# A change to a kernel

A Trainium2 kernel in Tile for eight cores. Each change is traced through the code before it is run; then its result is given, and at the end why.

## The inputs

From the reference program:

~~~python
D_MODEL = 1024
BATCH = 1
SEQ = 256
DEPTH = 2
HEAD_DIM = 64
ATT_WIDTH = D_MODEL // 2
ATT_HEADS = ATT_WIDTH // HEAD_DIM
SG_WIDTH = D_MODEL // 4
SG_GROUPS = 4
SG_GROUP_DIM = SG_WIDTH // SG_GROUPS
CONV_WIDTH = D_MODEL // 4
MIX_WIDTH = ATT_WIDTH + SG_WIDTH + CONV_WIDTH
Q_OFF = 0
K_OFF = Q_OFF + ATT_WIDTH
V_OFF = K_OFF + ATT_WIDTH
SGU_OFF = V_OFF + ATT_WIDTH
SGV_OFF = SGU_OFF + SG_WIDTH
CA_OFF = SGV_OFF + SG_WIDTH
CG_OFF = CA_OFF + CONV_WIDTH
IN_COLS = CG_OFF + CONV_WIDTH
MOBA_BLOCK = 256
MOBA_TOPK = 3
Q_CHUNK = 128
SG_CHUNK = 128
CONV_TAPS = 31
ROPE_THETA = 10000.0
N_EXPERTS = 16
N_EXPERT_GROUPS = 4
EXPERTS_PER_GROUP = N_EXPERTS // N_EXPERT_GROUPS
TOP_K = 2
D_EXPERT = D_MODEL // 2
LN_EPS = 1e-5
NEG = -1e30
DEEPNORM_ALPHA = (2.0 * DEPTH) ** 0.25
DEEPNORM_BETA = (8.0 * DEPTH) ** -0.25
kernel_name = "hymba_moba_gmlp_conformer_grouped_moe"
_drawn_inputs = setup_float32
def setup_float32(seed: int = 0) -> dict:
    key = jax.random.key(0)
    ks = jax.random.split(key, 24)
    f32 = jnp.float32
    nrm = lambda k, shape, sc: jax.random.normal(k, shape, f32) * sc
    gain = lambda k, shape: 1.0 + 0.02 * jax.random.normal(k, shape, f32)
    return {
        "x": jax.random.normal(ks[0], (BATCH, SEQ, D_MODEL), f32),
        "ln_in_g": gain(ks[1], (D_MODEL,)),
        "ln_in_b": nrm(ks[2], (D_MODEL,), 0.02),
        "w_in": nrm(ks[3], (DEPTH, D_MODEL, IN_COLS), D_MODEL ** -0.5),
        "w_out": nrm(ks[4], (DEPTH, MIX_WIDTH, D_MODEL), MIX_WIDTH ** -0.5 * DEEPNORM_BETA),
        "sg_ln_g": gain(ks[5], (DEPTH, SG_WIDTH)),
        "sg_ln_b": nrm(ks[6], (DEPTH, SG_WIDTH), 0.02),
        "sg_w": nrm(ks[7], (DEPTH, SG_GROUPS, SG_CHUNK, SG_CHUNK), SG_CHUNK ** -0.5),
        "sg_b": gain(ks[8], (DEPTH, SG_GROUPS, SG_CHUNK)),
        "conv_w": nrm(ks[9], (DEPTH, CONV_TAPS, CONV_WIDTH), CONV_TAPS ** -0.5),
        "conv_b": nrm(ks[10], (DEPTH, CONV_WIDTH), 0.02),
        "conv_ln_g": gain(ks[11], (DEPTH, CONV_WIDTH)),
        "conv_ln_b": nrm(ks[12], (DEPTH, CONV_WIDTH), 0.02),
        "ln_mix_g": gain(ks[13], (DEPTH, D_MODEL)),
        "ln_mix_b": nrm(ks[14], (DEPTH, D_MODEL), 0.02),
        "w_router": nrm(ks[15], (D_MODEL, N_EXPERTS), D_MODEL ** -0.5),
        "router_bias": nrm(ks[16], (N_EXPERTS,), 0.01),
        "w_gate": nrm(ks[17], (DEPTH, N_EXPERTS, D_MODEL, D_EXPERT), D_MODEL ** -0.5),
        "w_up": nrm(ks[18], (DEPTH, N_EXPERTS, D_MODEL, D_EXPERT), D_MODEL ** -0.5),
        "w_down": nrm(ks[19], (DEPTH, N_EXPERTS, D_EXPERT, D_MODEL), D_EXPERT ** -0.5 * DEEPNORM_BETA),
        "ln_ffn_g": gain(ks[20], (DEPTH, D_MODEL)),
        "ln_ffn_b": nrm(ks[21], (DEPTH, D_MODEL), 0.02),
    }
def setup_float32(seed=0):
    import zlib
    import numpy as np
    out = dict(_drawn_inputs(seed))
    spreads = {}
    factors = {'sg_ln_g': 14.596,
     'sg_ln_b': 17.202,
     'sg_b': 4.627,
     'conv_b': 3.012,
     'conv_ln_g': 4.413,
     'conv_ln_b': 8.0}
    for name, (base, spread) in spreads.items():
        noise = np.random.default_rng([zlib.crc32(name.encode()), seed]).standard_normal(out[name].shape)
        drawn = base * np.exp(spread * noise) if base else spread * noise
        out[name] = __import__('jax').numpy.asarray(drawn.astype(out[name].dtype))
    for name, factor in factors.items():
        out[name] = (out[name] * factor).astype(out[name].dtype)
    return out
def setup_inputs():
    return {k: jnp.asarray(v).astype(jnp.bfloat16) for k, v in setup_float32(0).items()}
~~~

## The kernel

This version passes the check below. Parts that the changes do not touch are left out, as marked.

~~~python
import numpy as np
import ml_dtypes
from concourse import mybir
import concourse.bass as bass
BF = mybir.dt.bfloat16
F32 = mybir.dt.float32
I32 = mybir.dt.int32
ALU = mybir.AluOpType
ACTF = mybir.ActivationFunctionType
AX = mybir.AxisListType
GROUPS = [list(range(8))]
ALL = ("core_a", "core_b", "hbm")
ALPHA = float((2.0 * 2) ** 0.25)
# ... lines 14 to 24 left out
def _consts():
    bf = ml_dtypes.bfloat16
    ident = np.eye(128, dtype=np.float32)
# ... lines 28 to 32 left out
    cb = np.concatenate([ident, ones / 1024.0, ones / 256.0, ones, cmask, tri, iota], axis=1).astype(bf)
# ... lines 34 to 39 left out
    rope = np.concatenate(
        [np.concatenate([c64 * 0.125, c64], 0), np.concatenate([s64 * 0.125, s64], 0)], axis=1
    ).astype(np.float32)
    pid, t, hf, c, r, p = np.ogrid[:8, :32, :2, :2, :4, :16]
    m = (c == pid // 4) & (32 * r + 16 * hf + p <= 32 * (pid % 4) + t)
    return cb, rope, m.reshape(256, 256).astype(np.float32).astype(bf)
def kernel(tc, ins, outs):
# ... lines 47 to 51 left out
    pid = nc.partition_id()
    with (
        tc.sbuf_pool(name="cst", bufs=1) as cp,
        tc.sbuf_pool(name="wts", bufs=1) as wp,
        tc.sbuf_pool(name="act", bufs=1) as ap,
        tc.sbuf_pool(name="tmp", bufs=1) as tp,
        tc.psum_pool(name="ps", bufs=8) as pp,
        tc.manual_schedule(engines={mybir.EngineType.Activation, mybir.EngineType.PE, mybir.EngineType.DVE, mybir.EngineType.Pool}),
    ):
        V, S, G, T = nc.vector, nc.scalar, nc.gpsimd, nc.tensor
        def ps(shape, dt=F32):
            return pp.tile(shape, dt, name="ps", tag="ps")
        DEP = mybir.DependencyInfo(mybir.DependencyClass.Sync, mybir.DependencyReason.DATA)
        def load(out, in_, after=None):
            d = nc.sync.dma_start(out=out, in_=in_)
# ... lines 67 to 73 stand in the diff
        ident, o1024, o256, ones, cmask, tri, iota = (cb[:, i * 128 : (i + 1) * 128] for i in range(7))
        pa0 = cp.tile([16, 128], BF, name="pa0")
        load(pa0[0:8, :], ins["ln_in_g"][:].rearrange("(r c) -> r c", c=128))
        load(pa0[8:16, :], ins["ln_in_b"][:].rearrange("(r c) -> r c", c=128))
        pb = cp.tile([124, 128], BF, name="pb")
        locs = {}
        def load_loc(l, parts, after=None):
            if l not in locs:
                locs[l] = wp.tile([128, 8, 1024], BF, name=f"loc{l}", tag="loc")
            w = ins["w_in"][l].rearrange("(k p) c -> p k c", p=128)
            for i in parts:
                load(locs[l][:, :, i * 256 : (i + 1) * 256], w[:, :, 1536 + i * 256 : 1792 + i * 256], after)
        def load_qkv(l, after=None):
            w = ins["w_in"][l].rearrange("(k p) c -> p k c", p=128)
            qk = wp.tile([128, 8, 2, 64], BF, name=f"qk{l}", tag="qk")
            load(qk[:, :, 0, :], w[:, :, bass.ds(pid * 64, 64)], after)
            load(qk[:, :, 1, :], w[:, :, bass.ds(pid * 64 + 512, 64)], after)
            qs = wp.tile([128, 8, 2, 64], BF, name=f"qs{l}", tag="qs")
            v = wp.tile([128, 8, 2, 64], BF, name=f"wv{l}", tag="wv")
            load(v[:, :, 0, :], w[:, :, bass.ds(pid * 64 + 1024, 64)], after)
# ... lines 94 to 100 left out
        def load_out(l, parts, after=None):
            if l not in wos:
                wos[l] = wp.tile([128, 8, 1024], BF, name=f"wo{l}", tag="wo")
            w = ins["w_out"][l].rearrange("(k p) c -> p k c", p=128)
# ... lines 105 to 119 stand in the diff
        paC = cp.tile([64, 128], BF, name="paC")
        rw = cp.tile([1, 272], BF, name="rw")
        wr_b = cp.tile([128, 8, 16], BF, name="wr_b")
        sgw = ap.tile([32, 2, 4, 128], BF, name="sgw", tag="fr1")
        tril = cp.tile([32, 256], BF, name="tril")
        rope = cp.tile([128, 2, 256], F32, name="rope")
        off = {}
        r = 0
        for n in ("sg_ln_g", "sg_ln_b", "conv_ln_g", "conv_ln_b", "conv_b", "ln_mix_g", "ln_mix_b", "ln_ffn_g", "ln_ffn_b"):
            off[n] = r
            r += 16 if n.startswith("ln") else 4
        nrow = r
        def load_rows(names, tr):
            for n in names:
                m = 16 if n.startswith("ln") else 4
                o = off[n]
                t_, o = (paA, o) if o < 20 else (paC, o - 20)
                dst = t_[o : o + m, :]
# ... lines 138 to 145 left out
        def bcast(apx, n):
            return apx.unsqueeze(1).to_broadcast([128, n, apx.shape[-1]])
        class Norm:
# ... lines 149 to 158 left out
            def sums(self):
                self.st = ps([128, 64])
                for k in range(self.n):
                    T.matmul(self.st[:], self.o, self.zz[:, k].rearrange("p a t -> p (a t)"), start=(k == 0), stop=(k == self.n - 1))
            def rstd(self):
                self.var = tp.tile([128, 32], F32, name=f"var{self.nm}")
                S.activation(self.var[:], self.st[:, 0:32], ACTF.Square)
                V.tensor_tensor(self.var[:], self.st[:, 32:64], self.var[:], op=ALU.subtract)
                S.activation(self.var[:], self.var[:], ACTF.Ln, bias=epst[:, self.eps : self.eps + 1])
                S.activation(self.var[:], self.var[:], ACTF.Exp, scale=-0.5)
            def center(self):
                self.d = tp.tile([128, self.n, 32], F32, name=f"d{self.nm}")
                V.tensor_tensor(self.d[:], self.z, bcast(self.st[:, 0:32], self.n), op=ALU.subtract)
                V.tensor_tensor(self.d[:], self.d[:], self.g, op=ALU.mult)
            def scale(self):
# ... lines 174 to 187 stand in the diff
        def diag_pool(dg, l, h, begin, end):
            for j in range(begin, end, 4):
                m = min(4, end - j)
                G.tensor_tensor(
                    dg[:, h, j : j + m, :],
                    ident.unsqueeze(1).to_broadcast([128, m, 128]),
                    taps(l, h)[:, j : j + m].unsqueeze(2).to_broadcast([128, m, 128]),
                    op=ALU.mult,
                )
        def diag_dve(dg, l, h, begin):
# ... lines 198 to 203 stand in the diff
            T.transpose(tx[:, k, :], x_sb[:, k * 128 : (k + 1) * 128], ident[0:32, 0:32])
        h_own = ap.tile([128, 8, 32], F32, name="h_own0", tag="h_own")
        hb = ap.tile([128, 8, 32], BF, name="hb0", tag="hb")
        xz = ap.tile([128, 8, 32], F32, name="xz", tag="z")
        V.tensor_copy(xz[:], tx[:])
        ln = Norm(xz[:], 8, o1024, (pT0[:, 0:8], pT0[:, 8:16]), "8")
        ln.squares()
        t = ps([128, 16], BF)
        T.transpose(t[:], pa0[:], ident[0:16, 0:16])
        V.tensor_copy(pT0[:], t[:])
# ... lines 214 to 219 stand in the diff
        ln.center()
        ln.scale()
        gate = ln.shift(hb[:])
        ln.shift(h_own[:])
        S.preload_act_table_set("exp_and_others")
        pT = cp.tile([128, 84], F32, name="pT")
        wrg = cp.tile([128, 2, 8, 16], F32, name="wrg")
        gwb = cp.tile([32, 4, 16], F32, name="gwb")
        rbias = cp.tile([32, 16], F32, name="rbias")
        wsT = cp.tile([128, 2, 4, 2, 32], BF, name="wsT")
        nident = cp.tile([32, 32], F32, name="nident")
        def prm(name, l, n=8):
            return pT[:, off[name] + n * l : off[name] + n * l + n]
        def prepare_rows(pa, o, n):
# ... lines 234 to 240 stand in the diff
                for c in range(2):
                    o = h * 128 + c * 64
                    G.tensor_tensor(
                        sgm[:, :, o : o + 64].rearrange("t a (r p) -> t a r p", p=16),
                        sgv[:, :, h],
                        tril[:, o : o + 64].rearrange("t (r p) -> t r p", p=16).unsqueeze(1).to_broadcast([32, 8, 4, 16]),
                        op=ALU.mult,
                    )
        def mixer_rows():
            t = ps([128, 16, 32], BF)
            for a in range(8):
                for h in range(2):
                    T.transpose(t[:, a * 2 + h, :], sgm[:, a, h * 128 : (h + 1) * 128], ident[0:32, 0:32])
            S.activation(wsT[:], t[:].rearrange("p (l g h) t -> p l g h t", l=2, g=4), ACTF.Copy)
        wsum = cp.tile([128, 4, 16], F32, name="wsum")
        onef = cp.tile([128, 32], F32, name="onef")
        def prepare_router():
            wrx = tp.tile([128, 8, 16], F32, name="wrx")
            for l in range(2):
                V.tensor_tensor(wrg[:, l], wr_b[:], prm("ln_mix_g", l).unsqueeze(2).to_broadcast([128, 8, 16]), op=ALU.mult)
                V.tensor_tensor(wrx[:], wr_b[:], prm("ln_mix_b", l).unsqueeze(2).to_broadcast([128, 8, 16]), op=ALU.mult)
                V.tensor_reduce(wsum[:, l, :], wrg[:, l].rearrange("p k e -> p e k"), axis=AX.X, op=ALU.add)
                V.tensor_reduce(wsum[:, 2 + l, :], wrx[:].rearrange("p k e -> p e k"), axis=AX.X, op=ALU.add)
        def router_rows():
            t = ps([32, 80])
# ... lines 266 to 283 stand in the diff
            S.activation(hl[:, :, 0, :], h_own[:], ACTF.Copy)
            V.tensor_tensor(hl[:, :, 1, :], h_own[:], hb[:], op=ALU.subtract)
            if l == 0:
                G.memset(gr[:, 0], 0.0)
                diag_pool(diag, 0, 0, 8, 24)
                diag_dve(diag, 0, 1, 15)
            def own_cols(base, n):
                p = ps([128, n, 2, 32])
                for m in range(n):
                    for k in range(8):
                        T.matmul(p[:, m].rearrange("p a t -> p (a t)"), loc[:, k, base + m * 128 : base + (m + 1) * 128], hl[:, k].rearrange("p a t -> p (a t)"), start=(k == 0), stop=(k == 7))
                return p
            def join(nm, p, n):
                o = ap.tile([128, n, 32], F32, name=nm, tag=nm)
                V.tensor_copy(o[:], p[:, :, 1, :])
                V.tensor_tensor(o[:], o[:], p[:, :, 0, :], op=ALU.add)
                return o
            def gelu_poly(o, x):
                V.tensor_scalar(o[:], o[:], 0.044715, 1.0, op0=ALU.mult, op1=ALU.add)
# ... lines 303 to 308 stand in the diff
            vv = join("vv", pvv, 2)
# ... lines 310 to 326 stand in the diff
            G.tensor_copy(gw[:, :, :, 32:64], gs_[:])
            if l == 0:
                diag_pool(diag, 0, 1, 0, 15)
                G.memset(onef[:], 1.0)
                G.tensor_scalar(nident[:], ident[0:32, 0:32], -1.0, None, op0=ALU.mult)
                prepare_mixer()
                arrange_qkv(qkv, V.tensor_copy)
# ... lines 334 to 343 stand in the diff
            lnv.squares()
            if l == 0:
# ... lines 346 to 352 stand in the diff
            V.tensor_tensor(kT[:], rt[64:128, 0, :], rt[64:128, 1, :], op=ALU.add)
# ... lines 354 to 361 stand in the diff
            V.tensor_copy(gw[:, :, :, 0:32], gr[:, bass.ds(pid, 1)].rearrange("p o a b t -> p (o a) b t"))
            lnv.center()
            lnv.scale()
            sc = ps([128, 384])
            T.matmul(sc[:, 0:128], ident, cmask, start=True, stop=False)
            T.matmul(sc[:, 0:128], qT[:, 0:128], kT[:, 0:128], start=False, stop=True)
            T.matmul(sc[:, 256:384], ident, cmask, start=True, stop=False)
            T.matmul(sc[:, 256:384], qT[:, 128:256], kT[:, 128:256], start=False, stop=True)
            T.matmul(sc[:, 128:256], qT[:, 128:256], kT[:, 0:128], start=True, stop=True)
            nm = tp.tile([128, 2], F32, name="nm")
            V.tensor_reduce(nm[:, 0:1], sc[:, 0:128], axis=AX.X, op=ALU.max, negate=True)
            V.tensor_reduce(nm[:, 1:2], sc[:, 128:384], axis=AX.X, op=ALU.max, negate=True)
            vn = ap.tile([128, 2, 32], F32, name="vn", tag="vn")
            lnv.shift(vn[:])
            vhl = ap.tile([128, 2, 2, 32], BF, name="vhl", tag="vhl")
            split(vhl[:, 0], vhl[:, 1], vn[:])
            cv = ps([128, 2, 2, 32])
            def conv(h, begin=0, end=31):
                for j in range(begin, end):
                    T.matmul(cv[:, h], diag[:, h, j, :], gw[:, h, :, 2 + j : 34 + j], start=(j == 0), stop=(j == 30))
            conv(0)
# ... lines 383 to 389 stand in the diff
            vtp = ps([32, 2, 256], BF)
            for a in range(2):
# ... lines 392 to 436 stand in the diff
            lnc = Norm(zc[:], 2, o256, (prm("conv_ln_g", l, 2), prm("conv_ln_b", l, 2)), "c")
            lnc.squares()
            lnc.sums()
            if l == 0:
                puu = own_cols(0, 2)
                mixer_rows()
                diag = wp.tile([128, 2, 31, 128], BF, name="dg1", tag="dg")
                diag_pool(diag, 1, 0, 0, 31)
            uu = join("uu", puu, 2)
            gsu = ap.tile([128, 2, 32], F32, name="gsu", tag="gsu")
            V.tensor_tensor(gsu[:], uu[:], uu[:], op=ALU.mult)
            gelu_poly(gsu, uu)
            lnc.rstd()
            S.activation(gsu[:], gsu[:], ACTF.Exp, scale=-2.0 * C_GELU)
            pm = [ps([128, 32]) for _ in range(2)]
            for g in range(4):
                o = pm[g // 2][(g % 2) * 64 : (g % 2) * 64 + 64, :]
# ... lines 454 to 459 stand in the diff
            hc = ap.tile([128, 2, 32], F32, name="hc", tag="hc")
            lnc.shift(hc[:])
            V.tensor_scalar(gsu[:], gsu[:], 1.0, None, op0=ALU.add)
            V.reciprocal(gsu[:], gsu[:])
            th = ap.tile([128, 2, 32], F32, name="th", tag="th")
            S.activation(th[:], hc[:], ACTF.Exp, scale=-1.0)
            V.tensor_scalar(th[:], th[:], 1.0, None, op0=ALU.add)
            V.reciprocal(th[:], th[:])
            V.tensor_tensor(gsu[:], gsu[:], uu[:], op=ALU.mult)
            V.tensor_tensor(th[:], th[:], hc[:], op=ALU.mult)
            ysf = ap.tile([128, 2, 32], F32, name="ysf", tag="ysf")
            for h in range(2):
                V.tensor_tensor(ysf[:, h, :], pm[h][:], gsu[:, h, :], op=ALU.mult)
            split(yh[:, 2:4, 0, :], yh[:, 2:4, 1, :], th[:])
# ... lines 474 to 476 left out
            wo = wos[l]
# ... lines 478 to 488 left out
            for i in range(4):
                for d in range(8):
                    T.matmul(mx[:, d, 0, :], wo[:, i, d * 128 : (d + 1) * 128], yt[:, i, :], start=False, stop=(i == 3 and d == 7), skip_group_check=True)
# ... lines 492 to 495 left out
            V.scalar_tensor_tensor(z[:], h_own[:], ALPHA, mx[:, :, 0, :], op0=ALU.mult, op1=ALU.add)
            V.tensor_tensor(z[:], z[:], mx[:, :, 1, :], op=ALU.add)
            h_mid = ap.tile([128, 8, 32], F32, name="h_mid", tag="h_mid")
            hmb = ap.tile([128, 8, 32], BF, name="hmb", tag="hb")
            ln = Norm(z[:], 8, o1024, (prm("ln_mix_g", l), prm("ln_mix_b", l)), "8")
            ln.squares()
            ln.sums()
# ... lines 503 to 536 stand in the diff
            V.tensor_tensor(pr6[:, :, 0:2], b4[:, :, 0:2], b4[:, :, 2:4], op=ALU.add)
            V.tensor_tensor(pr6[:, :, 2:4], b22[:, :, :, 0], b22[:, :, :, 1], op=ALU.add)
            V.tensor_tensor(pr6[:, :, 4:5], b4[:, :, 0:1], b4[:, :, 3:4], op=ALU.add)
            V.tensor_tensor(pr6[:, :, 5:6], b4[:, :, 1:2], b4[:, :, 2:3], op=ALU.add)
            gs = tp.tile([32, 4], F32, name="gs")
            V.tensor_reduce(gs[:], pr6[:], axis=AX.X, op=ALU.max)
            gm = tp.tile([32, 1], F32, name="gm")
            V.tensor_reduce(gm[:], gs[:], axis=AX.X, op=ALU.max)
            pen = tp.tile([32, 4], F32, name="pen")
            V.tensor_scalar(pen[:], gs[:], gm[:], -1e9, op0=ALU.is_lt, op1=ALU.mult)
            mb = tp.tile([32, 16], F32, name="mb")
            V.tensor_tensor(mb[:].rearrange("p (g e) -> p g e", e=4), b4, pen[:].unsqueeze(2).to_broadcast([32, 4, 4]), op=ALU.add)
            m8 = tp.tile([32, 8], F32, name="m8")
# ... lines 550 to 569 stand in the diff
            V.tensor_copy(gsel[:], gall)
            pp_ = ps([128, 2, 2])
            T.matmul(pp_[:].rearrange("p c e -> p (c e)"), tri, mk[:].rearrange("p c e -> p (c e)"), start=True, stop=False, skip_group_check=True)
            T.matmul(pp_[:, 1, :], ones, mk[:, 0, :], start=False, stop=True, skip_group_check=True)
            pos = tp.tile([128, 4], F32, name="pos")
            V.scalar_tensor_tensor(pos[:], pp_[:].rearrange("p c e -> p (c e)"), 1.0, mk[:].rearrange("p c e -> p (c e)"), op0=ALU.add, op1=ALU.mult)
            pcnt = ps([1, 2])
            T.matmul(pcnt[:], ones[:, 0:1], mk[:, 0, :], start=True, stop=False)
            T.matmul(pcnt[:], ones[:, 0:1], mk[:, 1, :], start=False, stop=True)
            cnt = tp.tile([1, 1], I32, name="cnt")
            def gather(p):
                ps_ = pos
                if p:
                    ps_ = tp.tile([128, 4], F32, name="posp")
                    V.tensor_scalar(ps_[:], pos[:], -64.0 * p, None, op0=ALU.add)
                Sl = ap.tile([128, 2, 2, 64], BF, name="Sl", tag=f"Sl{min(p, 1)}")
                V.tensor_tensor(
                    Sl[:].rearrange("p c e s -> p (c e) s"),
                    iota[:, 0:64].unsqueeze(1).to_broadcast([128, 4, 64]),
                    ps_[:].unsqueeze(2).to_broadcast([128, 4, 64]),
# ... lines 590 to 594 left out
                for hf in range(2):
                    pX = ps([128, 4, 128])
                    for k in range(4):
                        for c in range(2):
                            T.matmul(pX[:, k, :], Ht[:, c, (hf * 4 + k) * 128 : (hf * 4 + k + 1) * 128], Sl[:, c].rearrange("p e s -> p (e s)"), start=(c == 0), stop=(c == 1))
                    if hf == 0:
                        V.tensor_copy(X[:, 0:4, :], pX[:])
# ... lines 602 to 608 stand in the diff
                    Sl, X = first if p == 0 else gather(p)
                    acts = ap.tile([128, 2, 4, 64], BF, name="acts", tag="acts")
                    Sg = ap.tile([128, 2, 2, 64], BF, name="Sg", tag="Sg")
                    V.tensor_tensor(
                        Sg[:].rearrange("p c e s -> p (c e) s"),
                        Sl[:].rearrange("p c e s -> p (c e) s"),
                        gsel[:].rearrange("p c e -> p (c e)").unsqueeze(2).to_broadcast([128, 4, 64]),
                        op=ALU.mult,
                    )
                    for e in range(2):
                        pg, pu = (ps([128, 4, 64]) for _ in range(2))
                        for q_, w_ in ((pg, moe[(l, "g", e)]), (pu, moe[(l, "u", e)])):
                            for m in range(4):
                                for k in range(8):
                                    T.matmul(q_[:, m, :], w_[:, k, m * 128 : (m + 1) * 128], X[:, k, e * 64 : (e + 1) * 64], start=(k == 0), stop=(k == 7))
                        tt = tp.tile([128, 4, 64], F32, name="tt")
                        S.activation(tt[:], pg[:], ACTF.Tanh, scale=0.5)
                        V.scalar_tensor_tensor(tt[:], tt[:], 1.0, pg[:], op0=ALU.add, op1=ALU.mult)
                        V.tensor_tensor(acts[:, e], tt[:], pu[:], op=ALU.mult)
                    if p == npass - 1:
                        S.preload_act_table_set("natural_log_exp_and_others")
                    SgT = ap.tile([128, 256], BF, name="SgT", tag="SgT")
                    pst = ps([128, 2, 128], BF)
                    for c in range(2):
# ... lines 633 to 647 stand in the diff
                        for i in range(2):
                            dd = j * 2 + i
# ... lines 650 to 659 stand in the diff
            with tc.If(nmax <= 64) as few:
                experts(1, first)
            with few.Else():
                with tc.If(nmax <= 128) as some:
# ... lines 664 to 701 stand in the diff
~~~

## The check

Each version is built for the chip and then run in the instruction-level simulator with its race detector on. The run must end, and the outputs must be finite and agree with the reference within bounds. A version can fail by a data race, a semaphore race, a deadlock, NaN or inf, wrong values, a read of memory that it has not written, or a refusal by the build. The simulator fills memory that was never written with NaN and refuses most reads of bytes that still belong to an earlier tile. Tile gives a tile its slot at its first write; tiles of one tag take their slots in the order in which the code first writes them, while other ready work may be reordered; a deadlock over slots is found when the kernel is built. The race detector takes semaphore waits and drains, with what follows from them, as order. Queue order serves between TensorE's matmuls and transposes, except in the row-tile case below; on another engine it does not order a compute instruction's write after an earlier compute instruction's read, whatever the distance. It also counts as data races, when nothing orders them, two engines on one PSUM bank and 32-partition quadrant, reads included; two matmuls from different row tiles of one tiling mode into one bank and quadrant; and two Pool instructions in which different Q7 cores both read or both write the same 16 partitions, the cores being counted from each operand's start partition. A wait on an engine's compute instruction covers its earlier compute instructions. Most reads of SBUF or PSUM bytes last written under another tensor's name are refused, padding included.

## Change 1, to the kernel above

~~~diff
--- before.py
+++ after.py
@@ -67,7 +67,7 @@
             if after is not None:
                 tc.add_manual_dep(d.ins, after.ins.name, DEP, reason="load behind send")
             return d
-        x_sb = ap.tile([32, 1024], BF, name="x_sb", tag="ot")
+        x_sb = ap.tile([32, 1024], BF, name="x_sb", tag="htm")
         load(x_sb[:], ins["x"][0])
         cb = cp.tile([128, 896], BF, name="cb")
         load(cb[:], cb_d[:, :])
@@ -105,15 +105,16 @@
             for i in parts:
                 load(wos[l][:, 2 * i : 2 * i + 2, :], w[:, 2 * i : 2 * i + 2, :], after)
         moe = {}
-        def load_exp(l, nm, e, after=None):
+        def load_exp(l, nm, e, after=None, parts=(0, 1)):
             key = {"g": "w_gate", "u": "w_up", "d": "w_down"}[nm]
             shp = [128, 4, 1024] if nm == "d" else [128, 8, 512]
-            w = wp.tile(shp, BF, name=f"w{nm}{l}{e}", tag=f"wd{e}" if nm == "d" else f"w{nm}{l}{e}")
+            if (l, nm, e) not in moe:
+                moe[(l, nm, e)] = wp.tile(shp, BF, name=f"w{nm}{l}{e}", tag=f"wd{e}" if nm == "d" else f"w{nm}{l}{e}")
+            w = moe[(l, nm, e)]
             src = ins[key][l, e].rearrange("(k p) f -> p k f", p=128)
             n = shp[1] // 2
-            for i in range(2):
+            for i in parts:
                 load(w[:, i * n : (i + 1) * n, :], src[:, i * n : (i + 1) * n, :], after)
-            moe[(l, nm, e)] = w
         load(pb[:], ins["conv_w"][:, :, :].flatten().rearrange("(r c) -> r c", c=128))
         load_loc(0, (2, 3, 1))
         paA = cp.tile([20, 128], BF, name="paA")
@@ -174,14 +175,25 @@
                 return V.tensor_tensor(self.d[:], self.d[:], bcast(self.var[:], self.n), op=ALU.mult)
             def shift(self, out, eng=None):
                 return (eng or V).tensor_tensor(out, self.d[:], self.b, op=ALU.add)
+        def open_coll(stream, dst):
+            ctx = tc.collective(replica_groups=GROUPS, shared_outs=[dst[:]], sems=1, stream=stream)
+            return ctx, ctx.__enter__(), dst
+        def send(opened, dst_ap, src_ap, **kw):
+            ctx, cc, dst = opened
+            inc = cc.remote_dma_broadcast_einops(dst_ap, src_ap, remote_sem=cc.sems[0], **kw)
+            cc.wait_inc(cc.sems[0], inc, acquire=[dst[:]])
+            last = cc.last_trigger
+            ctx.__exit__(None, None, None)
+            return last
         def coll(stream, dst, dst_ap, src_ap, **kw):
-            with tc.collective(replica_groups=GROUPS, shared_outs=[dst[:]], sems=1, stream=stream) as cc:
-                inc = cc.remote_dma_broadcast_einops(dst_ap, src_ap, remote_sem=cc.sems[0], **kw)
-                cc.wait_inc(cc.sems[0], inc, acquire=[dst[:]])
-                return cc.last_trigger
+            return send(open_coll(stream, dst), dst_ap, src_ap, **kw)
+        def warm(n):
+            w = ps([128, 512])
+            for _ in range(n):
+                T.matmul(w[:], ident, cb[:, 0:512], start=True, stop=True)
         def split(dst_hi, dst_lo, src):
             V.tensor_copy(dst_hi, src)
-            V.tensor_tensor(dst_lo, src, dst_hi, op=ALU.subtract)
+            return V.tensor_tensor(dst_lo, src, dst_hi, op=ALU.subtract)
         cwT = cp.tile([128, 124], F32, name="cwT")
         def taps(l, h):
             return cwT[:, l * 62 : (l + 1) * 62].rearrange("p (j h) -> p h j", h=2)[:, h]
@@ -198,6 +210,10 @@
             for j in range(begin, 31):
                 V.tensor_scalar(dg[:, h, j, :], ident, taps(l, h)[:, j : j + 1], None, op0=ALU.mult)
         diag = wp.tile([128, 2, 31, 128], BF, name="dg0", tag="dg")
+        Hp = cp.tile([128, 8, 8, 32], BF, name="Hp")
+        opened = open_coll("Hp", Hp)
+        pidw = cp.tile([1, 1], BF, name="pidw")
+        V.tensor_copy(pidw[:], cb[0:1, bass.ds(pid, 1)])
         pT0 = cp.tile([128, 16], F32, name="pT0")
         tx = ps([128, 8, 32], BF)
         for k in range(8):
@@ -214,6 +230,7 @@
         t = ps([128, 124], BF)
         T.transpose(t[:], pb[:], ident[0:124, 0:124])
         ln.sums()
+        warm(6)
         V.tensor_scalar(cwT[:], t[:], 0.5, None, op0=ALU.mult)
         diag_pool(diag, 0, 0, 0, 8)
         ln.rstd()
@@ -234,7 +251,7 @@
             t = ps([128, 64], BF)
             T.transpose(t[:, 0:n], pa[:], ident[0:n, 0:n])
             V.tensor_copy(pT[:, o : o + n], t[:, 0:n])
-        sgm = ap.tile([32, 8, 256], BF, name="sgm", tag="fs")
+        sgm = ap.tile([32, 8, 256], BF, name="sgm", tag="rt")
         def prepare_mixer():
             sgv = sgw[:].rearrange("t l g (r h p) -> t (l g) h r p", h=2, p=16)
             for h in range(2):
@@ -266,18 +283,17 @@
             T.matmul(t[:, 0:64], onef[:], wsum[:].rearrange("p a e -> p (a e)"), start=True, stop=True)
             T.matmul(t[:, 64:80], ones[0:1, 0:32], rw[:, 0:16], start=True, stop=True)
             V.tensor_copy(gwb[:].rearrange("p a e -> p (a e)"), t[:, 0:64])
-            V.tensor_scalar(rbias[:], t[:, 64:80], 0.5, None, op0=ALU.add)
-        Hp = cp.tile([128, 8, 8, 32], BF, name="Hp")
+            V.tensor_copy(rbias[:], t[:, 64:80])
         gr = cp.tile([128, 9, 2, 2, 32], BF, name="gr")
-        def gather_h(hb):
-            return coll("Hp", Hp, Hp[:].rearrange("p r k t -> p r (k t)"), hb[:].rearrange("p k t -> p (k t)"), repeat="R p f -> S p R f")
+        def gather_h(opened, hb):
+            return send(opened, Hp[:].rearrange("p r k t -> p r (k t)"), hb[:].rearrange("p k t -> p (k t)"), repeat="R p f -> S p R f")
         for l in range(2):
-            gather_h(hb)
+            gather_h(opened, hb)
             if l == 0:
                 qkv = load_qkv(0, gate)
                 load(rope[:], rope_d[:, :].rearrange("p (a t) -> p a t", a=2), gate)
             else:
-                load_out(1, (1,), gate)
+                load_out(1, (3,), gate)
             qk, qs, wv = qkv
             loc = locs[l]
             hl = ap.tile([128, 8, 2, 32], BF, name="hl", tag="hl")
@@ -303,6 +319,8 @@
                 V.tensor_tensor(o[:], o[:], x[:], op=ALU.mult)
             pga = own_cols(512, 4)
             pvv = own_cols(256, 2)
+            if l == 1:
+                puu = own_cols(0, 2)
             ga_ = join("ga_", pga, 4)
             tg = ap.tile([128, 2, 32], F32, name="tg", tag="tg")
             S.activation(tg[:], ga_[:, 2:4, :], ACTF.Tanh, scale=0.5)
@@ -310,17 +328,16 @@
             gsv = ap.tile([128, 2, 32], F32, name="gsv", tag="gsv")
             S.activation(gsv[:], vv[:], ACTF.Square)
             glu = ap.tile([128, 2, 32], F32, name="glu", tag="glu")
-            gate = V.scalar_tensor_tensor(glu[:], tg[:], 1.0, ga_[:, 0:2, :], op0=ALU.add, op1=ALU.mult)
+            V.scalar_tensor_tensor(glu[:], tg[:], 1.0, ga_[:, 0:2, :], op0=ALU.add, op1=ALU.mult)
             gs_ = ap.tile([128, 2, 2, 32], BF, name="gs_", tag="gs_")
-            split(gs_[:, :, 0, :], gs_[:, :, 1, :], glu[:])
+            gate = split(gs_[:, :, 0, :], gs_[:, :, 1, :], glu[:])
             coll("gr", gr, gr[:, 1:9].rearrange("p r a b t -> p r (a b t)"), gs_[:].rearrange("p a b t -> p (a b t)"), repeat="R p f -> S p R f")
             if l == 0:
                 load_loc(0, (0,), gate)
                 load_out(0, (2, 3), gate)
                 load(rw[:, 16:272], ins["sg_b"][:, :, :].flatten().unsqueeze(0), gate)
             else:
-                load_exp(1, "g", 0, gate)
-                load_exp(1, "u", 0, gate)
+                load_out(1, (0, 1), gate)
             gw = ap.tile([128, 2, 2, 64], BF, name="gw", tag="gw")
             if l == 0:
                 diag_pool(diag, 0, 0, 24, 31)
@@ -334,10 +351,10 @@
             gelu_poly(gsv, vv)
             S.activation(gsv[:], gsv[:], ACTF.Tanh, scale=C_GELU)
             S.preload_act_table_set("natural_log_exp_and_others")
-            pqk = ps([128, 2, 256])
+            pqk = [ps([128, 256]) for _ in range(2)]
             for s_, w_ in ((0, qk), (1, qs)):
                 for k in range(8):
-                    T.matmul(pqk[:, s_, :], w_[:, k].rearrange("p a c -> p (a c)"), Hp[:, :, k, :], start=(k == 0), stop=(k == 7))
+                    T.matmul(pqk[s_][:], w_[:, k].rearrange("p a c -> p (a c)"), Hp[:, :, k, :], start=(k == 0), stop=(k == 7))
             gv = ap.tile([128, 2, 32], F32, name="gv", tag="gv")
             V.scalar_tensor_tensor(gv[:], gsv[:], 1.0, vv[:], op0=ALU.add, op1=ALU.mult)
             lnv = Norm(gv[:], 2, o256, (prm("sg_ln_g", l, 2), prm("sg_ln_b", l, 2)), "v", eps=1)
@@ -346,7 +363,8 @@
                 prepare_rows(paA, 0, 20)
             lnv.sums()
             rt = ap.tile([128, 2, 256], F32, name="rt", tag="rt")
-            V.tensor_tensor(rt[:], pqk[:], rope[:], op=ALU.mult)
+            for s_ in range(2):
+                V.tensor_tensor(rt[:, s_, :], pqk[s_][:], rope[:, s_, :], op=ALU.mult)
             qT = ap.tile([64, 256], BF, name="qT", tag="qT")
             kT = ap.tile([64, 256], BF, name="kT", tag="kT")
             V.tensor_tensor(qT[:], rt[0:64, 0, :], rt[0:64, 1, :], op=ALU.add)
@@ -354,8 +372,6 @@
             pv = ps([128, 256])
             for k in range(8):
                 T.matmul(pv[:], wv[:, k].rearrange("p a c -> p (a c)"), Hp[:, :, k, :], start=(k == 0), stop=(k == 7))
-            if l == 1:
-                puu = own_cols(0, 2)
             lnv.rstd()
             vT = ap.tile([128, 256], BF, name="vT", tag="vT")
             S.activation(vT[:], pv[:], ACTF.Copy)
@@ -383,7 +399,7 @@
             P = ap.tile([128, 384], BF, name="P", tag="P")
             sm = tp.tile([128, 2], F32, name="sm")
             S.activation(P[:, 0:128], sc[:, 0:128], ACTF.Exp, bias=nm[:, 0:1], accum_out=sm[:, 0:1])
-            gate = S.activation(P[:, 128:384], sc[:, 128:384], ACTF.Exp, bias=nm[:, 1:2], accum_out=sm[:, 1:2])
+            S.activation(P[:, 128:384], sc[:, 128:384], ACTF.Exp, bias=nm[:, 1:2], accum_out=sm[:, 1:2])
             pvt = ps([128, 2, 128], BF)
             for a in range(2):
                 T.transpose(pvt[:, a, :], vT[:, a * 128 : (a + 1) * 128], ident)
@@ -392,45 +408,46 @@
                 for h in range(2):
                     T.transpose(vtp[:, a, h * 128 : (h + 1) * 128], vhl[:, a, h, :], ident)
             vh = ap.tile([32, 2, 256], BF, name="vh", tag="vh")
-            V.tensor_copy(vh[:], vtp[:])
+            gate = V.tensor_copy(vh[:], vtp[:])
             va = ap.tile([128, 2, 2, 256], BF, name="va", tag="fr0")
             coll("va", va, va[:].rearrange("p h a c -> p h (a c)"), vh[:].rearrange("p a c -> p (a c)"), repeat="R (h p) f -> S (R p) h f", sizes={"h": 2, "p": 16})
             vd = ap.tile([128, 2, 128], BF, name="vd", tag="vd")
             S.activation(vd[:], pvt[:], ACTF.Copy)
             if l == 0:
                 load_out(0, (0,), gate)
-                load(wr_b[:], ins["w_router"][:, :].rearrange("(k p) e -> p k e", p=128), gate)
+            else:
+                load_exp(1, "g", 0, gate, (0,))
             rc = tp.tile([128, 2], F32, name="rc")
             V.reciprocal(rc[:], sm[:])
             V.tensor_scalar(P[:, 0:128], P[:, 0:128], rc[:, 0:1], None, op0=ALU.mult)
             V.tensor_scalar(P[:, 128:384], P[:, 128:384], rc[:, 1:2], None, op0=ALU.mult)
-            conv(1, 0, 16)
+            conv(1)
             ptp = ps([128, 384], BF)
             for i in range(3):
                 T.transpose(ptp[:, i * 128 : (i + 1) * 128], P[:, i * 128 : (i + 1) * 128], ident)
-            conv(1, 16, 31)
             PT = ap.tile([128, 384], BF, name="PT", tag="PT")
-            gate = V.tensor_copy(PT[:], ptp[:])
+            V.tensor_copy(PT[:], ptp[:])
             yp = ps([128, 256])
             T.matmul(yp[:, 0:128], vd[:, 0, :], PT[:, 0:128], start=True, stop=True)
             T.matmul(yp[:, 128:256], vd[:, 0, :], PT[:, 128:256], start=True, stop=False)
             T.matmul(yp[:, 128:256], vd[:, 1, :], PT[:, 256:384], start=False, stop=True)
             ya = ap.tile([128, 8, 32], BF, name="ya", tag="ya")
-            S.activation(ya[:].rearrange("p s t -> p (s t)"), yp[:], ACTF.Copy)
+            gate = S.activation(ya[:].rearrange("p s t -> p (s t)"), yp[:], ACTF.Copy)
             yr = ap.tile([128, 8, 32], BF, name="yr", tag="yr")
             coll("yr", yr, yr[:], ya[:], rearrange="R p S f -> S p R f")
             if l == 0:
                 load_out(0, (1,), gate)
+                load(wr_b[:], ins["w_router"][:, :].rearrange("(k p) e -> p k e", p=128), gate)
                 load_rows(("ln_mix_g", "ln_mix_b", "ln_ffn_g", "ln_ffn_b"), gate)
                 load(rw[:, 0:16], ins["router_bias"][:].unsqueeze(0), gate)
                 for e in range(2):
                     load_exp(0, "g", e, gate)
                     load_exp(0, "u", e, gate)
             else:
+                load_exp(1, "g", 0, gate, (1,))
+                load_exp(1, "u", 0, gate)
                 load_exp(1, "g", 1, gate)
                 load_exp(1, "u", 1, gate)
-                load_exp(1, "d", 0, gate)
-                load_exp(1, "d", 1, gate)
             zc = ap.tile([128, 2, 32], F32, name="zc", tag="zc")
             V.tensor_tensor(zc[:], cv[:, :, 0, :], prm("conv_b", l, 2).unsqueeze(2).to_broadcast([128, 2, 32]), op=ALU.add)
             V.tensor_tensor(zc[:], cv[:, :, 1, :], zc[:], op=ALU.add)
@@ -454,6 +471,7 @@
                 T.matmul(o, ones[0:1, 0:64], rw[:, 16 + l * 128 + g * 32 : 48 + l * 128 + g * 32], start=True, stop=False)
                 for i in range(4):
                     T.matmul(o, va[:, i // 2, i % 2, g * 64 : (g + 1) * 64], wsT[:, l, g, i // 2, :], start=False, stop=(i == 3))
+            warm(5)
             yh = ap.tile([128, 4, 2, 32], BF, name="yh", tag="yh")
             lnc.center()
             lnc.scale()
@@ -503,34 +521,40 @@
             pr = ps([32, 16])
             for k in range(8):
                 T.matmul(pr[:], z[:, k, :], wrg[:, l, k, :], start=(k == 0), stop=(k == 7))
-            ln.rstd()
-            S.preload_act_table_set("exp_and_others")
-            ln.center()
             junk = tp.tile([32, 32], F32, name="junk")
             mt = tp.tile([32, 2], F32, name="mt")
+            lg = tp.tile([32, 16], F32, name="lg")
+            ln.rstd()
             V.scalar_tensor_tensor(junk[:], ln.st[0:32, 0:32], 1.0, ident[0:32, 0:32], op0=ALU.mult, op1=ALU.mult, accum_out=mt[:, 0:1])
-            lg = tp.tile([32, 16], F32, name="lg")
+            ln.center()
             V.scalar_tensor_tensor(lg[:], gwb[:, l, :], mt[:, 0:1], pr[:], op0=ALU.mult, op1=ALU.subtract)
+            V.scalar_tensor_tensor(junk[:], ln.var[0:32, :], 1.0, nident[:], op0=ALU.mult, op1=ALU.mult, accum_out=mt[:, 1:2])
+            htm = ap.tile([32, 1024], BF, name="htm", tag="htm")
+            htg = ap.tile([32, 16], BF, name="htg", tag="htg")
             def half(h):
-                a, o = slice(4 * h, 4 * h + 4), htm[:, 512 * h : 512 * h + 512]
+                a = slice(4 * h, 4 * h + 4)
                 V.tensor_tensor(ln.d[:, a], ln.d[:, a], bcast(ln.var[:], 4), op=ALU.mult)
+                yield
                 V.tensor_tensor(hmb[:, a], ln.d[:, a], ln.b[:, a], op=ALU.add)
                 t_ = ps([32, 512], BF)
                 for k in range(4):
                     T.transpose(t_[:, k * 128 : (k + 1) * 128], hmb[:, 4 * h + k, :], ident)
-                return o, t_
-            htm = ap.tile([32, 1040], BF, name="htm", tag="htm")
-            h0 = half(0)
-            V.scalar_tensor_tensor(junk[:], ln.var[0:32, :], 1.0, nident[:], op0=ALU.mult, op1=ALU.mult, accum_out=mt[:, 1:2])
-            h1 = half(1)
+                S.activation(htm[:, 512 * h : 512 * h + 512], t_[:], ACTF.Copy)
+                yield
+            h0, h1 = half(0), half(1)
+            next(h0)
             V.scalar_tensor_tensor(lg[:], lg[:], mt[:, 1:2], gwb[:, 2 + l, :], op0=ALU.mult, op1=ALU.add)
             sg = tp.tile([32, 16], F32, name="sg")
-            S.activation(sg[:], lg[:], ACTF.Tanh, scale=0.5)
             bi = tp.tile([32, 16], F32, name="bi")
-            V.scalar_tensor_tensor(bi[:], sg[:], 0.5, rbias[:], op0=ALU.mult, op1=ALU.add)
-            for o, t_ in (h0, h1):
-                S.activation(o, t_[:], ACTF.Copy)
-            V.tensor_scalar(sg[:], sg[:], 0.5, 0.5, op0=ALU.mult, op1=ALU.add)
+            S.activation(sg[:], lg[:], ACTF.Exp, scale=-1.0)
+            next(h0)
+            V.tensor_scalar(sg[:], sg[:], 1.0, None, op0=ALU.add)
+            next(h1)
+            V.reciprocal(sg[:], sg[:])
+            next(h1)
+            warm(8)
+            S.preload_act_table_set("exp_and_others")
+            V.tensor_tensor(bi[:], sg[:], rbias[:], op=ALU.add)
             b4 = bi[:].rearrange("p (g e) -> p g e", e=4)
             pr6 = tp.tile([32, 4, 6], F32, name="pr6")
             b22 = bi[:].rearrange("p (g a b) -> p g a b", a=2, b=2)
@@ -550,20 +574,22 @@
             V.max(out=m8[:], in_=mb[:])
             ga = tp.tile([32, 16], F32, name="ga")
             gsum = tp.tile([32, 1], F32, name="gsum")
-            gate = V.scalar_tensor_tensor(ga[:], mb[:], m8[:, 1:2], sg[:], op0=ALU.is_ge, op1=ALU.mult, accum_out=gsum[:])
+            V.scalar_tensor_tensor(ga[:], mb[:], m8[:, 1:2], sg[:], op0=ALU.is_ge, op1=ALU.mult, accum_out=gsum[:])
             V.reciprocal(gsum[:], gsum[:])
-            V.tensor_scalar(htm[:, 1024:1040], ga[:], gsum[:], 0.5, op0=ALU.mult, op1=ALU.mult)
-            Ht = ap.tile([128, 2, 1040], BF, name="Ht", tag="Ht")
+            gate = V.tensor_scalar(htg[:], ga[:], gsum[:], 0.5, op0=ALU.mult, op1=ALU.mult)
+            Ht = ap.tile([128, 2, 1024], BF, name="Ht", tag="Ht")
+            Hg = ap.tile([128, 2, 16], BF, name="Hg", tag="Hg")
             coll("Ht", Ht, Ht[:], htm[:], repeat="R (h p) f -> S (R p) h f", sizes={"h": 2, "p": 16})
-            if l == 0:
-                load_exp(0, "d", 0, gate)
-                load_exp(0, "d", 1, gate)
+            coll("Hg", Hg, Hg[:], htg[:], repeat="R (h p) f -> S (R p) h f", sizes={"h": 2, "p": 16})
+            load_exp(l, "d", 0, gate)
+            load_exp(l, "d", 1, gate)
+            if l == 0:
                 load_loc(1, (2, 3, 1), gate)
                 qkv = load_qkv(1, gate)
             ln.shift(h_mid[:])
             if l == 0:
                 diag_pool(diag, 1, 1, 0, 31)
-            gall = Ht[:, :, bass.ds(pid * 2 + 1024, 2)]
+            gall = Hg[:, :, bass.ds(pid * 2, 2)]
             mk = tp.tile([128, 2, 2], BF, name="mk")
             V.tensor_scalar(mk[:], gall, 0.0, None, op0=ALU.not_equal)
             gsel = tp.tile([128, 2, 2], F32, name="gsel")
@@ -602,7 +628,7 @@
                     else:
                         S.activation(X[:, 4:8, :], pX[:], ACTF.Copy)
                 return Sl, X
-            fs = ap.tile([128, 8, 8, 32], BF, name="fs", tag="fs")
+            fs = [ap.tile([128, 8, 4, 32], BF, name=f"fs{h}", tag=f"fs{h}") for h in range(2)]
             def experts(npass, first):
                 po = [None] * 4
                 for p in range(npass):
@@ -633,15 +659,16 @@
                         T.transpose(pst[:, c, :], Sg[:, c].rearrange("p e s -> p (e s)"), ident)
                     V.tensor_copy(SgT[:].rearrange("p (r c q) -> p c r q", c=2, q=16), pst[:].rearrange("p c (r q) -> p c r q", q=16))
                     Y = ap.tile([128, 1024], BF, name="Y", tag="rt")
-                    for n in range(2):
-                        pY = ps([128, 512])
+                    for n in range(4):
+                        pY = ps([128, 256])
                         for m in range(4):
                             for e in range(2):
-                                T.matmul(pY[e * 64 : (e + 1) * 64, :], acts[:, e, m, :], moe[(l, "d", e)][:, m, n * 512 : (n + 1) * 512], start=(m == 0), stop=(m == 3))
-                        if n == 0:
-                            V.tensor_copy(Y[:, 0:512], pY[:])
+                                T.matmul(pY[e * 64 : (e + 1) * 64, :], acts[:, e, m, :], moe[(l, "d", e)][:, m, n * 256 : (n + 1) * 256], start=(m == 0), stop=(m == 3))
+                        o = Y[:, n * 256 : (n + 1) * 256]
+                        if n % 2 == 0:
+                            V.tensor_copy(o, pY[:])
                         else:
-                            S.activation(Y[:, 512:1024], pY[:], ACTF.Copy)
+                            S.activation(o, pY[:], ACTF.Copy)
                     for j in range(4):
                         if p == 0:
                             po[j] = ps([128, 2, 256])
@@ -650,10 +677,11 @@
                             T.matmul(po[j][:, i, :], Y[:, dd * 128 : (dd + 1) * 128], SgT[:], start=(p == 0 and i == 0), stop=(p == npass - 1 and i == 1), skip_group_check=True)
                 for j in range(4):
                     src = po[j][:].rearrange("p d (s t) -> p s d t", s=8)
+                    o = fs[j // 2][:, :, 2 * (j % 2) : 2 * (j % 2) + 2, :]
                     if j % 2 == 0:
-                        V.tensor_copy(fs[:, :, 2 * j : 2 * j + 2, :], src)
+                        V.tensor_copy(o, src)
                     else:
-                        S.activation(fs[:, :, 2 * j : 2 * j + 2, :], src, ACTF.Copy)
+                        S.activation(o, src, ACTF.Copy)
             first = gather(0)
             ET = mybir.EngineType
             nmax = nc.values_load(cnt[0:1, 0:1], engines=(ET.PE, ET.Activation, ET.DVE), min_val=0, max_val=256)
@@ -664,38 +692,47 @@
                     experts(2, first)
                 with some.Else():
                     experts(4, first)
-            fr = ap.tile([128, 8, 256], BF, name="fr", tag="fr0")
-            tr = coll("fr", fr, fr[:], fs[:].rearrange("p s k t -> p s (k t)"), rearrange="R p S f -> S p R f")
-            if l == 0:
+            warm(8)
+            fr = []
+            for h in range(2):
+                fr.append(ap.tile([128, 8, 128], BF, name=f"fr{h}", tag=f"fr{h}"))
+                tr = coll(f"fr{h}", fr[h], fr[h][:], fs[h][:].rearrange("p s k t -> p s (k t)"), rearrange="R p S f -> S p R f")
+            if l == 0:
+                opened = open_coll("Hp", Hp)
                 load_loc(1, (0,), tr)
-                load_out(1, (2, 3, 0), tr)
+                load_out(1, (2,), tr)
                 arrange_qkv(qkv, G.tensor_copy)
-            pf = ps([128, 8, 32])
-            for r_ in range(8):
-                T.matmul(pf[:].rearrange("p k t -> p (k t)"), ident, fr[:, r_, :], start=(r_ == 0), stop=(r_ == 7))
             z2 = ap.tile([128, 8, 32], F32, name="z2", tag="z")
-            V.scalar_tensor_tensor(z2[:], h_mid[:], ALPHA, pf[:], op0=ALU.mult, op1=ALU.add)
+            for h in range(2):
+                pf = ps([128, 4, 32])
+                for r_ in range(8):
+                    T.matmul(pf[:].rearrange("p k t -> p (k t)"), ident, fr[h][:, r_, :], start=(r_ == 0), stop=(r_ == 7))
+                V.scalar_tensor_tensor(z2[:, 4 * h : 4 * h + 4], h_mid[:, 4 * h : 4 * h + 4], ALPHA, pf[:], op0=ALU.mult, op1=ALU.add)
             h_own = ap.tile([128, 8, 32], F32, name="h_own", tag="h_own")
             hb = ap.tile([128, 8, 32], BF, name="hb", tag="hb")
             ln = Norm(z2[:], 8, o1024, (prm("ln_ffn_g", l), prm("ln_ffn_b", l)), "8")
             ln.squares()
             ln.sums()
+            warm(6)
             ln.rstd()
-            S.preload_act_table_set("exp_and_others")
             ln.center()
-            gate = ln.scale()
-            ln.shift(hb[:])
-            if l == 0:
+            if l == 0:
+                S.preload_act_table_set("exp_and_others")
+                ln.scale()
+                gate = ln.shift(hb[:])
                 ln.shift(h_own[:])
-        ot = ap.tile([32, 1024], BF, name="ot", tag="ot")
-        for hf in range(2):
+        for h in range(2):
+            a = slice(4 * h, 4 * h + 4)
+            V.tensor_tensor(ln.d[:, a], ln.d[:, a], bcast(ln.var[:], 4), op=ALU.mult)
+            V.tensor_tensor(hb[:, a], ln.d[:, a], ln.b[:, a], op=ALU.add)
             pt = ps([32, 512], BF)
             for k in range(4):
-                T.transpose(pt[:, k * 128 : (k + 1) * 128], hb[:, hf * 4 + k, :], ident)
-            if hf == 0:
-                V.tensor_copy(ot[:, 0:512], pt[:])
+                T.transpose(pt[:, k * 128 : (k + 1) * 128], hb[:, h * 4 + k, :], ident)
+            ot = ap.tile([32, 512], BF, name=f"ot{h}", tag=f"ot{h}")
+            if h == 0:
+                S.activation(ot[:], pt[:], ACTF.Copy)
             else:
-                S.activation(ot[:, 512:1024], pt[:], ACTF.Copy)
-        og = wp.tile([32, 8, 1024], BF, name="og", tag="wo")
-        coll("og", og, og[:], ot[:], repeat="R p f -> S p R f")
-        nc.sync.dma_start(out=outs[0][0].rearrange("(r p) d -> p r d", p=32), in_=og[:])
+                V.tensor_copy(ot[:], pt[:])
+            og = wp.tile([32, 8, 512], BF, name=f"og{h}", tag=("wo", "loc")[h])
+            coll(f"og{h}", og, og[:], ot[:], repeat="R p f -> S p R f")
+            nc.sync.dma_start(out=outs[0][0][:, h * 512 : (h + 1) * 512].rearrange("(r p) d -> p r d", p=32), in_=og[:])
~~~

### Trace

1. Hunks in order.
 - `x_sb` moves from tag "ot" to "htm".
 - `load_exp` gains `parts` and makes its tile once per key.
 - `coll` splits into `open_coll` and `send`; `warm(n)` adds matmuls into a fresh `ps` bank; `split` returns its second instruction.
 - `Hp` is made and opened early; `pidw` is a new [1,1] tile.
 - `sgm` moves from tag "fs" to "rt".
 - `rbias` loses its 0.5; `gather_h` takes `opened`.
 - Layer 1's `puu` is computed earlier; DMA gates and their loads are rearranged.
 - `pqk` becomes two banks and `rt` is written in two halves.
 - `conv(1)` is no longer split; `warm(5)` follows the `pm` matmuls.
 - Router: sigmoid by Exp, generators `half`, `htg`/`Hg` apart from `htm`/`Ht`.
 - `fs`, `fr`, `pf` and the output are halved; `pY` is [128,256] four times; `ot0/ot1` and `og0/og1` use tags "ot0", "ot1", "wo", "loc".

2. `x_sb` under "htm": is it released before `htm` is written? Its readers are the transposes `T.transpose(tx[:, k, :], x_sb[...])` at the start. `htm` is first written in layer 0's `half(0)`, which depends on the whole mixer. The old reader precedes the new writer in data, and both tiles are [32,1024] bf16.

3. `load_exp`: for (1,"g",0), part (0,) comes first and creates the tile, and part (1,) then reuses `moe[(1,"g",0)]`. With n = 4, the rows are 0:4 and 4:8, so all eight k are covered. (1,"u",0), (1,"g",1) and (1,"u",1) use the default parts. The "d" weights now load in both layers through `load_exp(l, "d", e, gate)`; tag `wd{e}` is shared, and layer 0's readers in `experts` precede layer 1's load.
 `load_out` parts for l = 1 are (2,) after the fr sends, (3,) after the gather, and (0, 1) after gr. All four are present.

4. `warm`: operands `ident` and `cb[:, 0:512]` are written by the `cb` load. Output 512 fp32 is 2048 bytes, one bank. Nobody reads it, so its release needs only its own PE matmuls. Could it starve the eight slots? In `warm(8)` after the experts, the four `po` banks have readers issued beforehand, so their banks come free without anything later.

5. `open_coll("Hp")`: are two collectives interleaved? In layer 0, the open stands before the loop and `gather_h` is the first send. In layer 1, the open follows both fr sends and nothing else is sent before `gather_h`. `Hp` was last read by layer 0's qk and v matmuls, earlier than the second open, so the destination can be declared ready. `pidw` reads `cb[0:1, bass.ds(pid, 1)]`, inside the 896 columns.

6. `sgm` under "rt", pool `ap` with `bufs=1`. Which tile gets the slot first, and when is it given back? `sgm` is [32, 8, 256] bf16, 4096 bytes per partition; `rt` is [128, 2, 256] F32, also 512 × 4 = 2048 bytes per partition. The slot takes the larger size, which is no problem in itself. The order of first writes matters.
 - Layer 0, after `gw[:, :, :, 32:64]`: `prepare_mixer()` runs, whose `G.tensor_tensor(sgm[...], ...)` is `sgm`'s first write. `sgm` takes the only "rt" slot.
 - Then `pqk`, `lnv.sums()`, and `V.tensor_tensor(rt[:, s_, :], pqk[s_][:], rope[:, s_, :], op=ALU.mult)`: the first write of `rt`. It must wait until `sgm` is released.
 - `sgm`'s readers are `T.transpose(t[:, a * 2 + h, :], sgm[:, a, ...])` in `mixer_rows()`.

7. Where is `mixer_rows()` called? The printed call is in the block `if l == 0: puu = own_cols(0, 2); mixer_rows(); ...` after `lnc.sums()`. On PE, this follows the matmuls `T.matmul(sc[:, 0:128], qT[:, 0:128], kT[:, 0:128], ...)`, the `ptp` transposes and the `yp` matmuls.
 The chain is: `rt` waits for the `sgm` release; the release waits for the `mixer_rows` transposes; those stand on PE behind the `sc` matmuls; these need `qT` and `kT`; these are sums of `rt[0:64]` and `rt[64:128]`. The chain closes on itself.

8. Can it be escaped? Question one: could PE take the `sgm` transposes earlier? PE is listed in `tc.manual_schedule(engines=...)`. Even if they were otherwise ready, their output `t = ps([128, 16, 32], BF)` has tag "ps", whose tiles are first written in code order. `ptp` comes earlier under that tag, and its first write transposes `P`, which needs the Exp of `sc`, hence `qT`, hence `rt`. So `t` cannot be written before `rt` is.
 Question two: could `rt` take the slot before `sgm`? Tiles of one tag are first written in code order, and `prepare_mixer()` stands before the `rt` writes.
 Question three: did the old tag have this shape? Under "fs", the next tile was `fs`, written only in `experts`, after `mixer_rows()`. That order was acyclic. Moving to "rt" inverts it: a tile that is needed between `sgm`'s write and its read now wants the same slot.

9. Remaining places, briefly. `pqk[s_]` is [128,256] F32, half a bank each in its own bank. In layer 1, `puu` stays live through attention beside `sc` and `cv`; the other banks (pv, `lnv.st`, pvt, vtp, ptp, yp) drain by in-order readers, so eight suffices.
 Router arithmetic: `sg` becomes 1/(1+exp(-lg)), and `bi = sg + rbias` replaces 0.5·tanh + 0.5 + bias; equal. `htg` keeps the factor 0.5 on gates that pairs with `(tanh + 1)·pg`, so the scale is unchanged.
 `half` generators: each `next(h0)`, `next(h0)`, `next(h1)`, `next(h1)` stops at a yield, with both `htm` halves written before the send. `Hg` has columns `pid * 2` to `pid * 2 + 1`, at most 15 of 16.

10. `fs`/`fr` halves: j = 0,1 write `fs[0]`, k = 0:2 and 2:4; j = 2,3 write `fs[1]`. "fr0" holds `va` (2·2·256 bf16 = 2048 bytes) and then `fr0` (8·128 bf16 = 2048); "fr1" holds `sgw`, read by `prepare_mixer` long before. `og0` on "wo" and `og1` on "loc" follow layer 1's last weight reads. `hb` in the last layer is fully written by the two halves before each transpose.

11. Weighing: the only fault found is the slot cycle on "rt" in layer 0, and it holds on every schedule because both the data chain and the tag order force it. It is a matter of slots, so the build should report it before any simulation. The forecast is a deadlock: `rt` waits for `sgm`, whose transposes in `mixer_rows()` wait, through `sc`, `P` and `ptp`, for `rt`.

Verdict before the run: it deadlocks (chance of passing: 3 in 100).

### Result

The version deadlocked.

~~~text
concourse.bass_interp.DeadlockException: Deadlock detected!
Tile rt_378 (needed by I-379, InstTensorTensor from kernel.py::367) is waiting for a slot of tag 'rt' (without tag= or offset=, a tile's tag is its name) of pool 'act' (bufs=1); all of that tag's slots are held by sgm_216.
If the tiles on a line above must be live at the same time, raise bufs= for their tag or give some of them another tag.
Core 0, ins I-380, InstTensorTensor from kernel.py::367 deadlocked waiting for instruction I-379, InstTensorTensor from kernel.py::367 to start in instruction I-380
Core 0, ins I-383, InstTensorTensor from kernel.py::370 deadlocked waiting for instruction I-379, InstTensorTensor from kernel.py::367 to complete in instruction I-383
Core 0, ins I-383, InstTensorTensor from kernel.py::370 deadlocked waiting for instruction I-380, InstTensorTensor from kernel.py::367 to complete in instruction I-383
Core 0, ins I-384, InstTensorTensor from kernel.py::371 deadlocked waiting for instruction I-379, InstTensorTensor from kernel.py::367 to complete in instruction I-384
Core 0, ins I-384, InstTensorTensor from kernel.py::371 deadlocked waiting for instruction I-380, InstTensorTensor from kernel.py::367 to complete in instruction I-384
Core 0, ins I-384, InstTensorTensor from kernel.py::371 deadlocked waiting for instruction I-383, InstTensorTensor from kernel.py::370 to start in instruction I-384
Core 0, ins I-396, InstTensorTensor from kernel.py::167 deadlocked waiting for instruction I-384, InstTensorTensor from kernel.py::371 to start in instruction I-396
Core 0, ins I-397, InstActivation from kernel.py::168 deadlocked waiting for instruction I-396, InstTensorTensor from kernel.py::167 to complete in instruction I-397
Core 0, ins I-398, InstActivation from kernel.py::169 deadlocked waiting for instruction I-397, InstActivation from kernel.py::168 to complete in instruction I-398
Core 0, ins I-400, InstActivation from kernel.py::377
~~~

## Trying a fix

Steps 6 to 8 found this fault. The message's `rt_378` is layer 0's `rt`, refused at I-379; `sgm_216` is the holder of the only slot. The listing is cut at I-400. `sgm` needs a tag next written after `mixer_rows()`; `fs0` is one.

~~~diff
--- before.py
+++ after.py
@@ -252,5 +252,5 @@
             T.transpose(t[:, 0:n], pa[:], ident[0:n, 0:n])
             V.tensor_copy(pT[:, o : o + n], t[:, 0:n])
-        sgm = ap.tile([32, 8, 256], BF, name="sgm", tag="rt")
+        sgm = ap.tile([32, 8, 256], BF, name="sgm", tag="fs0")
         def prepare_mixer():
             sgv = sgw[:].rearrange("t l g (r h p) -> t (l g) h r p", h=2, p=16)
~~~

`fs0` is first written in `experts`, after the transposes of `sgm`, so `rt` finds its slot free and no cycle is left. Slot `rt` shrinks from 4096 to 2048 bytes per partition and `fs0` grows from 2048 to 4096, so the total stays. The risk is a second fault that the deadlock hid, in the early `open_coll`, the split collectives or the bank count; the printed lines show none, which makes a pass likely. Chance of passing: 86 in 100.

The patched version passed the check.

The run confirms that the first write of `sgm` no longer keeps layer 0's `rt` out, and that no second fault was hidden; the patched version was not run on a chip. The patch cures the fault for the check. Every other hunk stays, and `sgm` and `rt` no longer share a slot; the transposes of `sgm` still come after the writes of layer 0's `rt`, as step 8 shows. It gives up nothing in the space total: the 2048 bytes that `rt` gives back go to `fs0`. "refused at I-379" is false: the message says "waiting for a slot".

## Why change 1 failed

The deciding rule is in the stated check: a tile gets its slot at its first write, and tiles of one tag are first written in code order. With `bufs=1`, the second tile then waits for the last use of the first. Before the change, the tag "fs" protected these lines: its next tile was written only in `experts`, after `mixer_rows()`.

On a chip. The build stops while the instructions are being ordered, so no program exists and nothing reaches a chip.

The trace in hindsight. The forecast was right, and by the real cause. Step 6 found the shared slot, step 7 closed the chain, and step 8 decided it by ruling out an early transpose through the order of the "ps" tiles.

One claim is false. Step 10 says `hb` "is fully written by the two halves before each transpose"; the first half's transposes come before the second half's write, and each reads only its own half.

Step 9's "eight suffices" was not a full count of the banks. The patched version keeps those lines and passes, which settles that the banks suffice in the check, and likewise that the halved `fs` and `fr`, the router and the output pass it.

To carry over. When a tile moves to another tag with `bufs=1`, list that tag's tiles in order of first write, and check, for the moved tile and for the tile before it, that no use of the tile depends on the first write of the next tile of the tag.
